# A change to a kernel

A Trainium2 kernel in raw Bass. Each change is traced through the code before it is run; then its result is given, and at the end why.

## The inputs

From the reference program:

~~~python
D_MODEL = 1024
BATCH = 1
SEQ = 1024
DEPTH = 1
DEC_BATCH = 1
DEC_SEQ = 1024
PAST_LEN = 128
D_MIX = D_MODEL
HEAD_DIM = 64
N_Q_HEADS = 8
N_KV_HEADS = 2
D_ATT = N_Q_HEADS * HEAD_DIM
D_KV = N_KV_HEADS * HEAD_DIM
D_LRU = D_MIX - D_ATT
N_LRU_BLOCKS = 8
LRU_BLOCK = D_LRU // N_LRU_BLOCKS
CONV_W = 4
CONV_PAD_LEFT = 2
LRU_C = 8.0
D_IN = D_ATT + 2 * D_KV + 2 * D_LRU
SPLITS = (D_ATT, D_ATT + D_KV, D_ATT + 2 * D_KV, D_ATT + 2 * D_KV + D_LRU)
GRID_W = 64
ROPE_THETA = 10000.0
ROPE_FREQS = HEAD_DIM // 4
Q_BLOCK = 128
N_EXPERTS = 64
TOP_K = 6
N_GROUPS = 8
TOPK_GROUPS = 4
D_EXPERT = 256
D_SHARED = 256
ROUTED_SCALE = 2.5
MOE_BLOCK = 128
N_MOD = 6
EPS = 1e-6
DN_ALPHA = (2.0 * DEPTH) ** 0.25
DN_BETA = (8.0 * DEPTH) ** -0.25
kernel_name = 'hybrid_rglru_gqa_moe_encoder'
~~~

The reference program's inputs, by name, type and shape:

~~~text
x_prompt: float32 [1, 1024, 1024]
x_sample: float32 [1, 1024, 1024]
c_prompt: float32 [1, 1024]
c_sample: float32 [1, 1024]
w_ada: float32 [1, 1024, 6144]
b_ada: float32 [1, 6144]
w_in: float32 [1, 1024, 1792]
q_norm_g: float32 [1, 64]
k_norm_g: float32 [1, 64]
conv_w: float32 [1, 4, 512]
conv_b: float32 [1, 512]
lru_wa: float32 [1, 2, 8, 64, 64]
lru_ba: float32 [1, 2, 512]
lru_wx: float32 [1, 2, 8, 64, 64]
lru_bx: float32 [1, 2, 512]
lru_lambda: float32 [1, 2, 512]
attn_out_g: float32 [1, 512]
lru_out_g: float32 [1, 512]
w_out: float32 [1, 1024, 1024]
ln1_g: float32 [1, 1024]
ln1_b: float32 [1, 1024]
w_router: float32 [1, 1024, 64]
router_bias: float32 [1, 64]
w_exp_in: float32 [1, 64, 1024, 512]
w_exp_out: float32 [1, 64, 256, 1024]
w_sh_in: float32 [1, 1024, 512]
w_sh_out: float32 [1, 256, 1024]
ln2_g: float32 [1, 1024]
ln2_b: float32 [1, 1024]
~~~

## The kernel

This version passes the check below. Parts that the changes do not touch are left out, as marked.

~~~python
from contextlib import ExitStack
import numpy as np
import concourse.bass as bass
from concourse import mybir
F32 = mybir.dt.float32
I32 = mybir.dt.int32
U32 = mybir.dt.uint32
ALU = mybir.AluOpType
ACT = mybir.ActivationFunctionType
AX = mybir.AxisListType
P = 128
D = 1024
KD = D // P
# ... lines 14 to 32 left out
N_EXP = 64
# ... lines 34 to 36 left out
D_E = 256
ROUTED_SCALE = 2.5
GRID_W = 64
RING = 4
HALVES = 2
ROWS = P // HALVES
CUMS = RING + 1 + N_EXP
# ... lines 44 to 55 left out
def front(nc, a, keep, hr, qx, cst, mod_d, lru_d, list_d, acc_d, u2_d, apart):
# ... lines 57 to 62 left out
    W2 = 2 * D
    used = []
    with ExitStack() as ctx:
        sb = lambda n, s, d=F32: ctx.enter_context(nc.sbuf_tensor("fr_" + n, s, d))
        ps = lambda n, s: ctx.enter_context(nc.psum_tensor("fr_" + n, s, F32))
        sem = lambda n: used.append(nc.alloc_semaphore("fr_" + n)) or used[-1]
# ... lines 69 to 71 left out
        xg = sb("xg", [P, 4, D])
# ... lines 73 to 109 left out
        mod2 = t12[:].rearrange("p a f -> p (a f)")[:, 0:D].rearrange("p (q f) -> p q f", q=4)
# ... lines 111 to 164 left out
        def _(sp):
# ... lines 166 to 172 left out
            def features(n):
# ... lines 174 to 178 left out
                sp.dma_start(wf[:, n % 4, :, :], a["w_in"][:, col:col + P].rearrange("(k p) f -> p k f", p=P)).then_inc(wf_in[n % 4], 16)
# ... lines 180 to 183 left out
            def second(n):
# ... lines 185 to 187 left out
                sp.dma_start(w2[:, n % 6, :], a["w_ada"][k * P:(k + 1) * P, W2 + q * D:W2 + (q + 1) * D]).then_inc(w2_in[n % 6], 16)
# ... lines 189 to 200 left out
            for s in range(NB * SLOTS):
# ... lines 202 to 212 left out
                if s == 12:
                    sp.wait_ge(p2_mm, 32)
                    sp.dma_start(wq[:], a["w_in"][:, 0:D_QKV].rearrange("(k p) f -> p k f", p=P)).then_inc(wq_in, 16)
# ... lines 216 to 657 left out
def attention(nc, hr, mod_d, lru_d, acc_d, w_out, chan_gain, qx, keep, lruT, shared, apart):
# ... lines 659 to 665 left out
    with ExitStack() as ctx:
        sb = lambda n, s, d=F32: ctx.enter_context(nc.sbuf_tensor(n, s, d))
        ps = lambda n, s: ctx.enter_context(nc.psum_tensor(n, s, F32))
        sem = lambda n: used.append(nc.alloc_semaphore("at_" + n)) or used[-1]
# ... lines 670 to 714 left out
        def _(sp):
# ... lines 716 to 722 left out
            row = lambda b, n: mod_d[b:b + 1, n * D:(n + 1) * D].partition_broadcast(P)
# ... lines 724 to 843 left out
        def _(pe):
# ... lines 845 to 868 left out
            def values(m, part):
                if part == 0:
                    pe.wait_ge(t0_copied, GQ * (m + 1))
                    pe.wait_ge(t1_copied, GQ * (m + 1))
                    if m:
                        pe.wait_ge(att_ready, m)
                heads, _ = tile_cols(m)
                b = m // 2 // KT
                for k in (2 * part, 2 * part + 1):
                    for g in range(NKV):
                        i = nc.tensor.matmul(pO[g * HD:(g + 1) * HD, heads, :], v[:, b * KT + k, g * HD:(g + 1) * HD],
                                             pT[:, m % 2, k, 2 * g:2 * g + 2, :], start=(k == 0), stop=(k == KT - 1))
                if part == 3:
                    i.then_inc(av_mm, 1)
            def row_sums(m):
                pe.wait_ge(rrb_ready, m + 1)
                if m:
                    pe.wait_ge(rr_copied, m)
                for i in range(2):
                    r = nc.tensor.transpose(pB[:, i * P:(i + 1) * P], rrb[:, i, :, :].rearrange("p g d -> p (g d)"), ident)
                r.then_inc(rr_mm, 1)
            def square_sum(col, src, ready, t, done, copies):
                pe.wait_ge(ready, t + 1)
                if copies:
                    pe.wait_ge(rr_copied, copies)
                nc.tensor.matmul(pB[:, SS + col + t:SS + col + t + 1], src[:], ones[:, 0:1], start=True, stop=True).then_inc(done, 1)
            scores(0)
            scores(1)
            for n in range(END):
                if n < HEADS:
                    transposes(n)
                if n + 2 < HEADS:
                    scores(n + 2)
                if 0 <= n // GQ - 1 < GROUPS:
                    values(n // GQ - 1, n % GQ)
                m = is_group(n, 5)
                if m is not None:
                    row_sums(m)
                t = recurrence_tile(n, 4)
                if t is not None:
                    square_sum(NT, lsum, lsum_ready, t, ssl_mm, turned(n))
                t = is_tile(n, 16)
                if t is not None:
                    square_sum(0, asum, asum_ready, t, ssa_mm, turned(n))
    nc.clear_and_free_semaphores(used)
    nc.all_engine_barrier()
def experts(nc, ctx, u2_d, acc_d, count_d, block_row, left, weights, cst, places_left, own, banks, signals, apart):
    FH = 2 * D_E
    FC = D_E // P
    Q = D // 4
    S = 32
    wi, wo, g2, xg, raw, gidx, w_in, w_out, gathered, raw_in = left
    w_exp_in, w_exp_out = weights
    ident = cst[:, 0, :]
    wsi, wso, sl, hg, hT = places_left
    pL, pA, pY, pH, pG = banks
    tables_out, z_stored, z_ready, u2_stored = signals
    own_in, own_out = own
    sem = lambda n: ctx.enter_context(nc.semaphore("ex_" + n))
    sidx = ctx.enter_context(nc.sbuf_tensor("ex_sidx", [P, 2], I32))
    piece = lambda flat, k, n=1: flat[:, k * 2 * P:(k + n) * 2 * P]
    xT = piece(wsi, 0, 8).rearrange("p (u k t) -> p u k t", u=2, k=KD)
    G, tokf = piece(wsi, 8, 4), piece(wsi, 12)[:, 0:P]
    tok, wgt, second = piece(wsi, 13).bitcast(I32), piece(wsi, 14), piece(wsi, 15)
    y = piece(wso, 8, 8).rearrange("p (u d) -> p u d", u=2)
    spread = piece(wso, 0, 2).rearrange("p (g a j) -> p g a j", g=4, a=4)
    quarter = piece(wso, 4, 4).bitcast(I32).rearrange("p (b g) -> p b g", g=4)
    raw_rows = raw.rearrange("p c t x -> p (c t) x")
    u2_q = u2_d.rearrange("t (a f) -> (t a) f", a=4)
    tokf_ready, spread_ready, entries_mm, spread_mm, entries_ready, quarter_ready = (
        sem("tokf_ready"), sem("spread_ready"), sem("entries_mm"), sem("spread_mm"), sem("entries_ready"), sem("quarter_ready"))
    gidx_ready, sidx_ready, scattered = sem("gidx_ready"), sem("sidx_ready"), sem("scattered")
    y_free = sem("y_free")
    in_ready, out_ready = sem("in_ready"), sem("out_ready")
    in_loaded, out_loaded, gate_ready = sem("in_loaded"), sem("out_loaded"), sem("gate_ready")
    x_turned, h_mm, silu_ready, h_ready, g_mm, g_copied, y_mm, y_ready = (
        sem("x_turned"), sem("h_mm"), sem("silu_ready"), sem("h_ready"), sem("g_mm"), sem("g_copied"), sem("y_mm"), sem("y_ready"))
    MINB, MAXB = T * TOP_K // P, P
    IN_PARTS = ((0, 2), (2, 4), (4, 8))
    def pairs(eng):
        return eng.value_load(count_d[:, CUMS:CUMS + 1], min_val=MINB - 3, max_val=MAXB - 3) // 2
    def sync_part(sp):
        def load_in(r, src):
            sp.dma_start(wi[:, r, :, :], src).then_inc(w_in[r], 16)
        def load_out(r, src):
            sp.dma_start(wo[:, r, :, :], src).then_inc(w_out[r], 16)
        def in_place(r, uses):
            sp.wait_ge(w_in[r], uses * 16)
            sp.sem_inc(in_loaded, 1)
# ... lines 958 to 977 stand in the diff
            if not isinstance(b, int) or b >= 2:
                pool.wait_ge(x_turned, b - 1)
            nc.gpsimd.tensor_copy(gidx[:, u, :], quarter[:, bass.ds(b, 1), :].rearrange("p a g -> p (a g)")).then_inc(gidx_ready, 1)
        def gather(b, u):
            pool.wait_ge(gidx_ready, b + 1)
            passed(pool, apart)
            for g in range(4):
                nc.gpsimd.indirect_dma_start(xg[:, u, g, :], None, u2_q, bass.IndirectOffsetOnAxis(ap=gidx[:, u, g:g + 1].bitcast(U32), axis=0)).then_inc(gathered[u], 16)
        pool.wait_ge(quarter_ready, 1)
        pool.sem_inc(gidx_ready, 1)
        places(1, 1)
        gather(1, 1)
        pool.wait_ge(entries_ready, 2)
        for b in range(2, 4):
            places(b, b - 2)
            gather(b, b - 2)
        for s in range(len(z_stored)):
            pool.wait_ge(z_stored[s], 16 * ((NT - 1 - s) // len(z_stored) + 1))
        pool.wait_ge(tables_out, 32)
        n = pairs(pool)
        def add(b, u, more, last=False):
            nc.gpsimd.tensor_copy(sidx[:, u:u + 1], tok[:, bass.ds(b, 1)]).then_inc(sidx_ready, 1)
            if more:
                places(b + 4, u)
            pool.wait_ge(sidx_ready, b + 1)
            pool.wait_ge(y_ready, b + 2)
            passed(pool, apart)
            nc.gpsimd.indirect_dma_start(acc_d, bass.IndirectOffsetOnAxis(ap=sidx[:, u:u + 1].bitcast(U32), axis=0), y[:, u, :], None,
                                         compute_op=ALU.add).then_inc(scattered, 16)
            if more:
                gather(b + 4, u)
            if not last:
                pool.wait_ge(scattered, b * 16 + 16)
                pool.sem_inc(y_free, 1)
        with pool.Fori(0, n) as t:
            for u in range(2):
                add(t * 2 + u, u, True)
        for j in range(4):
            add(n * 2 + j, j % 2, False, j == 3)
    def scalar_part(act):
        def silu(b):
            act.wait_ge(h_mm, b + 2)
            if not isinstance(b, int):
                act.wait_ge(h_ready, b)
            nc.scalar.activation(sl[:], pH[:, 0:D_E], ACT.Silu).then_inc(silu_ready, 1)
        here, there = act.alloc_register("ex_own_here"), act.alloc_register("ex_own_there")
        def kept(reg):
            return act.snap(reg, min_val=0, max_val=N_EXP - 1)
        def expert_of(b):
            return act.value_load(block_row[1:2, bass.ds(b, 1)], min_val=0, max_val=N_EXP - 1)
        def first_weights(e, parts):
            act.wait_ge(in_loaded, e + 1)
            slot = e % RING
            for k0, k1 in parts:
                nc.scalar.activation(own_in(k0, k1), wi[:, bass.ds(slot, 1), k0:k1, :].rearrange("p a k f -> p (a k f)"), ACT.Copy).then_inc(in_ready, 1)
        def second_weights(e):
            act.wait_ge(out_loaded, e + 1)
            nc.scalar.activation(own_out, wo[:, bass.ds(e % RING, 1), :, :].rearrange("p a c d -> p (a c) d"), ACT.Copy).then_inc(out_ready, 1)
        act.wait_ge(entries_mm, 1)
        nc.scalar.activation(wgt[:, 0:P], pA[:, 1, 0:P], ACT.Copy).then_inc(entries_ready, 1)
        act.wait_ge(tables_out, 32)
        n = pairs(act)
        act.reg_mov(here, expert_of(1))
        for r in range(2):
            act.wait_ge(u2_stored[r], 16 * NT // 2)
        first_weights(kept(here), IN_PARTS)
        silu(0)
        act.wait_ge(out_loaded, 1)
        nc.scalar.activation(own_out, wo[:, 0, :, :], ACT.Copy).then_inc(out_ready, 1)
        def gated_rows(b):
            act.wait_ge(g_mm, b + 1)
            nc.scalar.activation(hT[:], pG[:, 0:FC * P].rearrange("p (c t) -> p c t", t=P), ACT.Copy).then_inc(g_copied, 1)
        with act.Fori(0, n + 1) as t:
            for u in range(2):
                b = t * 2 + u
                gated_rows(b)
                act.reg_mov(there, expert_of(b + 2))
                first_weights(kept(there), IN_PARTS[:2])
                silu(b + 1)
                first_weights(kept(there), IN_PARTS[2:])
# ... lines 1058 to 1072 left out
    def vector_part(dve):
# ... lines 1074 to 1077 left out
        def gate(b):
            dve.wait_ge(silu_ready, b + 1)
            nc.vector.tensor_tensor(hg[:], sl[:], pH[:, D_E:FH], ALU.mult).then_inc(h_ready, 1)
# ... lines 1081 to 1092 left out
        def result(b, u):
            dve.wait_ge(y_ready, b + 1)
            nc.vector.scalar_tensor_tensor(G, g2[:, 1, :], second[:, bass.ds(b, 1)], g2[:, 0, :], ALU.mult, ALU.add).then_inc(gate_ready, 1)
# ... lines 1096 to 1098 left out
            nc.vector.scalar_tensor_tensor(y[:, u, :], pY[:].rearrange("p a f -> p (a f)"), wgt[:, bass.ds(b, 1)], G, ALU.mult, ALU.mult).then_inc(y_ready, 1)
# ... lines 1100 to 1109 left out
    def tensor_part(pe):
# ... lines 1111 to 1122 left out
        def expert_of(b):
            return pe.value_load(block_row[0:1, bass.ds(b, 1)], min_val=0, max_val=N_EXP - 1)
# ... lines 1125 to 1134 left out
        def first_block():
            pe.wait_ge(in_loaded, 1)
            pe.wait_ge(x_turned, 1)
            for k in range(KD):
                m = nc.tensor.matmul(pH[:], xT[:, 0, k, :], wi[:, 0, k, :], start=(k == 0), stop=(k == KD - 1))
            m.then_inc(h_mm, 1)
        def first(b, u, e):
# ... lines 1142 to 1144 left out
            slot = e % RING
            for p, (k0, k1) in enumerate(IN_PARTS):
# ... lines 1147 to 1149 left out
                for k in range(k0, k1):
                    nc.tensor.matmul(pH[low, :], xT[:, u, k, low], wi[:, bass.ds(slot, 1), k, :].rearrange("p a f -> p (a f)"), start=(k == 0), stop=(k == KD - 1))
# ... lines 1152 to 1158 left out
        def second(b):
# ... lines 1160 to 1164 left out
            slot = e % RING
            for h in range(2):
                cols = slice(h * 512, (h + 1) * 512)
                for c in range(FC):
                    nc.tensor.matmul(pY[low, h, :], hT[:, c, low], wo[:, bass.ds(slot, 1), c, cols].rearrange("p a d -> p (a d)"), start=(c == 0), stop=(c == FC - 1))
# ... lines 1170 to 1186 left out
def output(nc, ctx, acc_d, count_d, ln2_rows, y_d, places_left, added, apart):
    ring, ln, xt, half, small, others = places_left
    pairs, MAXB, scattered, h_mm = added
    sem = lambda n: ctx.enter_context(nc.semaphore("out_" + n))
    z = ring[:].rearrange("p r k f -> p (r k f)").rearrange("p (t d) -> p t d", d=D)
    junk = xt[:, 0:2, :]
    z_other = [flat[:, k * D:(k + 1) * D] for flat in others for k in range(flat.shape[1] // D)]
# ... lines 1194 to 1197 left out
    def sync_part(sp):
        blocks = sp.value_load(count_d[:, RING + N_EXP:RING + N_EXP + 1], min_val=T * TOP_K // P, max_val=MAXB)
# ... lines 1200 to 1216 left out
    def scalar_part(act):
        def mean(t):
# ... lines 1219 to 1221 left out
            nc.scalar.activation(junk[:, 0, :], z[:, t, :], ACT.Copy, scale=-1.0 / D, accum_out=nmu[:, t:t + 1]).then_inc(mean_ready, 1)
# ... lines 1223 to 1230 left out
    def vector_part(dve):
# ... lines 1232 to 1234 left out
        def variance(t):
            dve.wait_ge(squared, t + 1)
            nc.vector.tensor_scalar(ve[:, t:t + 1], sqs[:, t:t + 1], 1.0 / D, EPS, ALU.mult, ALU.add).then_inc(var_ready, 1)
# ... lines 1238 to 1251 left out
def mixing(nc, x, mod_d, w_out, weights, shared, keep, qx, lruT, u2_d, route, left, exp_weights, result, apart):
    wo, cg, cst, grow, mrow, rms = shared
    w_router, w_sh_in, w_sh_out, router_bias, ln1_rows, iota_d, token, quad_d = weights
    list_d, acc_d, count_d, block_d = route
    first_w, second_w, gates, xg, raw, gidx, w_in_exp, w_out_exp, gathered, raw_in = left
    GQ = NQ // NKV
    NX = 3
    FC = D_E // P
    KT = NT // NB
    LATE = NT - 4
    with ExitStack() as ctx:
        sb = lambda n, s, d=F32: ctx.enter_context(nc.sbuf_tensor(n, s, d))
        ps = lambda n, s: ctx.enter_context(nc.psum_tensor(n, s, F32))
        sem = lambda n: ctx.enter_context(nc.semaphore("mx_" + n))
        wsi, wso = sb("mx_wsi", [P, KD, 2 * D_E + N_EXP]), sb("mx_wso", [P, NB, D_E // P, D])
        rb, ln, iota, tokf = sb("mx_rb", [P, N_EXP]), sb("mx_ln", [P, 2, D]), sb("mx_iota", [P, N_EXP]), sb("mx_tokf", [P, 1])
        attT, stg, ut = keep[0], keep[1][:].rearrange("p b g t -> p b (g t)"), keep[2][:].rearrange("p (s n) d -> p s (n d)", s=2)
        xt = sb("mx_x", [P, NX, D])
        uT_last = qx[:].rearrange("p a i t -> p (a i) t")
        sl = sb("mx_silu", [P, D_E])
        hg = sb("mx_h", [P, D_E])
        hT = sb("mx_hT", [P, FC, P])
        g2 = sb("mx_g2", [P, D])
# ... lines 1275 to 1310 left out
        rows = lambda i: xt[:, i % NX, :] if i < NT - 1 else g2[:]
        in_ln = lambda k: ln[:, 0, k * D_E:(k + 1) * D_E]
        silu_of = lambda i: in_ln(i - NT + 2) if NT - 2 <= i < NT else sl[:]
        gated_of = lambda i: in_ln(i - NT + 4) if NT - 2 <= i < NT else hg[:]
        bank_of = lambda i: pA[:, i - NT + 2, :] if NT - 2 <= i < NT else pH[:]
        result_of = lambda i: pL if i == NT - 1 else pU
        block_row = junk[0:HALVES, 1, 0:2, :].rearrange("p a e -> p (a e)").bitcast(I32)
        R1, R2, V1, V2 = range(4)
        UP, LOG, RNK = 0, D_E, D_E + N_EXP
        FIRST = N_EXP + D_E
        once, x_in, stg_in, wo_folded = sem("once"), [sem(f"x_in{s}") for s in range(NX)], [sem("stg_in0"), sem("stg_in1")], sem("wo_folded")
        grow_in, tokf_in, ln_in, w_in, r_in = sem("grow_in"), sem("tokf_in"), sem("ln_in"), sem("w_in"), sem("r_in")
        pl_mm, pa_mm, l_added, a_added = sem("pl_mm"), sem("pa_mm"), sem("l_added"), sem("a_added")
        var1, rstd1, x1_ready, z_stored, var2, rstd2, u2_ready, u2_stored = (
            sem("var1"), sem("rstd1"), sem("x1_ready"), [sem(f"z_stored{s}") for s in range(NX)], sem("var2"), sem("rstd2"), sem("u2_ready"),
            [sem("u2_stored0"), sem("u2_stored1")])
        up_mm, ut_mm, ut_copied, h_mm, silu_ready, h_ready, ht_mm, ht_copied = (sem("up_mm"), sem("ut_mm"), sem("ut_copied"), sem("h_mm"), sem("silu_ready"), sem("h_ready"),
                                                                        sem("ht_mm"), sem("ht_copied"))
        log_mm, ez_ready, y_mm, z_ready, g2_in, wso_folded = sem("log_mm"), sem("ez_ready"), sem("y_mm"), sem("z_ready"), sem("g2_in"), sem("wso_folded")
        m_ready, rank_mm, slots_ready, listed = sem("m_ready"), sem("rank_mm"), sem("slots_ready"), [sem("listed0"), sem("listed1")]
        count_mm, tables_ready, tables_out, steps, tok0_ready = sem("count_mm"), sem("tables_ready"), sem("tables_out"), sem("dve_steps"), sem("tok0_ready")
        blocks_mm, rms_ready = sem("blocks_mm"), sem("rms_ready")
        gate_in, gate_diff, ids_in, gidx_ready = sem("gate_in"), sem("gate_diff"), sem("ids_in"), sem("gidx_ready")
        qT_flat = keep[0][:].rearrange("p i t -> p (i t)")
        wsi_flat, wso_flat = wsi[:].rearrange("p k f -> p (k f)"), wso[:].rearrange("p b c d -> p (b c d)")
        in_places = keep[2][:].rearrange("p n d -> p (n d)"), ln[:].rearrange("p a d -> p (a d)")
        own_in = lambda k0, k1: in_places[k0 // 4][:, k0 % 4 * 512:(k0 % 4 + k1 - k0) * 512]
        (exp_sync, exp_pool, exp_act, exp_places, exp_dve, exp_pe), added = experts(nc, ctx, u2_d, acc_d, count_d, block_row, left, exp_weights, cst, (wsi_flat, wso_flat, sl, hg, hT), (own_in, mrow[:, 1, :, :]),
                                                               (pL, pA, pU, pH, pB), (tables_out, z_stored, z_ready, u2_stored), apart)
        out_sync, out_pool, out_act, out_dve = output(nc, ctx, acc_d, count_d, *result, (left[0], ln, xt, half[:, 0:1], oh[:].rearrange("p k e -> p (k e)"), (qT_flat, wsi_flat, wso_flat)), added, apart)
        block = ctx.enter_context(nc.Block())
        @block.sync
        def _(sp):
            def load_x(t):
                if t == NT - 1:
                    sp.wait_ge(wso_folded, NB * FC)
                elif t >= NX:
                    sp.wait_ge(z_stored[t % NX], 16 * (t // NX))
                sp.dma_start(rows(t), x[t * P:(t + 1) * P, :]).then_inc(x_in[t % NX], 16)
            def load_wo(c):
                if c >= 2:
                    sp.wait_ge(wo_folded, c - 1)
                sp.dma_start(stg[:, c % 2, :], w_out[:, 1 - c // GQ, c % GQ, :]).then_inc(stg_in[c % 2], 16)
            def store_z(t):
                sp.wait_ge(z_ready, t + 1)
                sp.dma_start(acc_d[t * P:(t + 1) * P, :], rows(t)).then_inc(z_stored[t % NX], 16)
            sp.dma_start(tokf[:], token).then_inc(tokf_in, 16)
            sp.dma_start(quad[:], quad_d).then_inc(tokf_in, 16)
            load_x(0)
            sp.dma_start(ln[:], ln1_rows.partition_broadcast(P)).then_inc(ln_in, 16)
            load_x(1)
            sp.dma_start(wsi[:, :, N_EXP:], w_sh_in.rearrange("(k p) f -> p k f", p=P)).then_inc(w_in, 16)
            gate2 = lambda b: mod_d[b:b + 1, 5 * D:6 * D].partition_broadcast(P)
            for b in range(NB):
                sp.dma_start(wso[:, b, :, :], w_sh_out.rearrange("(c p) d -> p c d", p=P)).then_inc(w_in, 16)
            sp.dma_start(g2[:], gate2(0)).then_inc(g2_in, 16)
            for dst, src in ((wsi[:, :, 0:N_EXP], w_router), (rb[:], router_bias.partition_broadcast(P)), (iota[:], iota_d.partition_broadcast(P))):
                sp.dma_start(dst, src).then_inc(r_in, 16)
            load_x(2)
            sp.dma_start(grow[:], mod_d[1:2, 2 * D:3 * D].partition_broadcast(P)).then_inc(grow_in, 16)
            load_wo(0)
            load_wo(1)
            for i in range(NT):
                if i == 1:
                    sp.wait_ge(wso_folded, FC)
                    sp.dma_start(g2[:], gate2(1)).then_inc(g2_in, 16)
                if i == KT - 1:
                    for c in range(2, 6):
                        load_wo(c)
                if 2 <= i <= LATE + 1:
                    store_z(i - 2)
                if i >= 2 and i + 1 < NT:
                    load_x(i + 1)
                sp.wait_ge(u2_ready, i + 1)
                sp.dma_start(u2_d[i * P:(i + 1) * P, :], ut[:, i % 2, :]).then_inc(u2_stored[i % 2], 16)
                if i == KT - 1:
                    load_wo(6)
                    load_wo(7)
                if i == KT:
                    for b in range(NB):
                        sp.dma_start(gates[:, b, :], gate2(b)).then_inc(gate_in, 16)
            sp.wait_ge(pl_mm, NT)
            sp.wait_ge(pa_mm, NT)
            sp.dma_start(first_w[:, 0, :, :], exp_weights[0][0].rearrange("(k p) f -> p k f", p=P)).then_inc(w_in_exp[0], 16)
            sp.dma_start(second_w[:, 0, :, :], exp_weights[1][0].rearrange("(c p) d -> p c d", p=P)).then_inc(w_out_exp[0], 16)
            for r in range(2):
                sp.wait_ge(listed[r], 16 * TOP_K * NT // 2)
            for q in range(4):
                sp.dma_start(ids[32 * q:32 * q + 32, :].unsqueeze(2), list_d[0:P, 0:1].rearrange("(g j) c -> j g c", g=4), allow_slow_non_contiguous=True).then_inc(ids_in, 16)
            sp.wait_ge(tables_ready, 5)
            sp.dma_start(count_d, cumi[0:1, :]).then_inc(tables_out, 16)
            sp.dma_start(block_d[:, 0:HALVES * P].rearrange("a (c p) -> (a c) p", p=P), block_row).then_inc(tables_out, 16)
            for t in range(LATE, NT):
                store_z(t)
            sp.wait_ge(h_mm, NT)
            sp.wait_ge(tables_out, 32)
            exp_sync(sp)
            out_sync(sp)
        @block.gpsimd
        def _(pool):
            nc.gpsimd.memset(half[:], -0.5).then_inc(once, 1)
            nc.gpsimd.memset(Msum[:], 0.0).then_inc(once, 1)
            nc.gpsimd.memset(cumi[:], 0).then_inc(once, 1)
            pool.wait_ge(once, 3)
            nc.gpsimd.tensor_tensor(rms[:], rms[:], half[:], ALU.pow).then_inc(rms_ready, 1)
            for i in range(NT + 2):
                if i < NT:
                    pool.wait_ge(var1, i + 1)
                    nc.gpsimd.tensor_tensor(sm[:, R1:R1 + 1], sm[:, V1:V1 + 1], half[:, 0:1], ALU.pow).then_inc(rstd1, 1)
                    pool.wait_ge(var2, i + 1)
                    nc.gpsimd.tensor_tensor(sm[:, R2:R2 + 1], sm[:, V2:V2 + 1], half[:, 0:1], ALU.pow).then_inc(rstd2, 1)
                if i >= 2:
                    pool.wait_ge(slots_ready, i - 1)
                    passed(pool, apart)
                    r = i % 2
                    for k in range(TOP_K):
                        nc.gpsimd.indirect_dma_start(list_d, bass.IndirectOffsetOnAxis(ap=slots[:, r, k:k + 1].bitcast(U32), axis=0),
                                                     entry[:, r, k, :], None).then_inc(listed[r], 16)
            for r in range(2):
                pool.wait_ge(listed[r], 16 * TOP_K * NT // 2)
            pool.wait_ge(tables_ready, 1)
            passed(pool, apart)
            for c in range(HALVES):
                nc.gpsimd.indirect_dma_start(raw[:, c, :, :].rearrange("p t c -> p (t c)"), None, list_d.rearrange("(b t) c -> b (t c)", t=ROWS),
                                             bass.IndirectOffsetOnAxis(ap=blk[:, c:c + 1].bitcast(U32), axis=0)).then_inc(raw_in, 16)
            for r in range(2):
                pool.wait_ge(u2_stored[r], 16 * NT // 2)
            pool.wait_ge(gidx_ready, 1)
            passed(pool, apart)
            for g in range(4):
                nc.gpsimd.indirect_dma_start(xg[:, 0, g, :], None, u2_d.rearrange("t (a f) -> (t a) f", a=4),
                                             bass.IndirectOffsetOnAxis(ap=gidx[:, 0, g:g + 1].bitcast(U32), axis=0)).then_inc(gathered[0], 16)
            exp_pool(pool)
            out_pool(pool)
        @block.scalar
        def _(act):
            def silu_table():
                nc.scalar.activation(dummy[:], cst[:, 0, 0:1], ACT.Silu)
            def turned(i):
                act.wait_ge(ut_mm, i)
                if 1 < i <= LATE + 1:
                    act.wait_ge(up_mm, i - 1)
                elif i > 1:
                    act.wait_ge(log_mm, i - 1 - LATE)
                if LATE < i < NT:
                    for a in range(2):
                        c = nc.scalar.activation(late_cols(i, a), pU[:, a, :].rearrange("p (k t) -> p k t", t=P), ACT.Copy)
                    c.then_inc(ut_copied, 1)
                else:
                    nc.scalar.activation(uT_last, pU[:].rearrange("p a (k t) -> p (a k) t", t=P), ACT.Copy).then_inc(ut_copied, 1)
            def silu(i):
                act.wait_ge(h_mm, i)
                if i == NT - 2:
                    act.wait_ge(x1_ready, NT)
                elif i == NT:
                    act.wait_ge(h_ready, LATE + 1)
                elif 1 < i < NT - 2:
                    act.wait_ge(h_ready, i - 1)
                nc.scalar.activation(silu_of(i), bank_of(i)[:, N_EXP:FIRST] if i <= LATE else bank_of(i)[:, 0:D_E], ACT.Silu).then_inc(silu_ready, 1)
            def gated_rows(i):
                act.wait_ge(ht_mm, i)
                if i > 1:
                    act.wait_ge(y_mm, i - 1)
                nc.scalar.activation(hT[:], bank_of(i)[:, 0:FC * P].rearrange("p (c t) -> p c t", t=P), ACT.Copy).then_inc(ht_copied, 1)
            def scores(i, logits):
                if i <= LATE:
                    act.wait_ge(h_mm, i)
# ... lines 1478 to 1504 left out
        def _(dve):
# ... lines 1506 to 1526 left out
            def fold_shared(b):
                if b == 0:
                    dve.wait_ge(w_in, 48)
# ... lines 1530 to 1564 left out
            def gate(i):
                dve.wait_ge(silu_ready, i + 1)
                up = bank_of(i + 1)[:, D_E:2 * D_E]
                if i < LATE:
                    dve.wait_ge(up_mm, i + 1)
                    up = pB[:, UP:UP + D_E]
# ... lines 1571 to 1624 left out
            def tables():
# ... lines 1626 to 1654 left out
                nc.vector.tensor_copy(cumi[:, RING + 1:RING + 1 + N_EXP], done).then_inc(tables_ready, 1)
# ... lines 1656 to 1701 left out
        def _(pe):
# ... lines 1703 to 1711 left out
            def project(out, which, src, i, h):
                for j in range(GQ):
                    m = nc.tensor.matmul(out[:, h, :], src[:, j, i * P:(i + 1) * P], wo[:, which, j, h * 512:(h + 1) * 512],
# ... lines 1715 to 1724 left out
            def shared_in(i, k0=0, k1=KD):
# ... lines 1726 to 1731 left out
                else:
                    pe.wait_ge(w_in, 48)
                    pe.wait_ge(r_in, 48)
                if i <= LATE:
# ... lines 1736 to 1742 left out
                    for k in range(KD):
                        m = nc.tensor.matmul(pB[:, UP:UP + D_E], uT(i, k), wsi[:, k, FIRST:], start=(k == 0), stop=(k == KD - 1))
# ... lines 1745 to 1813 left out
                    lru_half(i + 1, 1)
            shared_in(LATE + 1)
            turn(NT)
            pe.wait_ge(ut_copied, NT)
            pe.wait_ge(l_added, NT)
            logits(NT, pL[:, 0, 0:N_EXP])
            gated(LATE + 1)
            shared_out(LATE + 1)
            rank(NT - 1, NT - 1)
            shared_in(LATE + 2)
            shared_in(LATE + 3, 0, KD // 2)
            rank(NT, NT)
            nc.tensor.matmul(pL[:, 1, 0:N_EXP], ones, M[:], start=True, stop=False)
            nc.tensor.matmul(pL[:, 1, 0:N_EXP], ones, Msum[:], start=False, stop=True).then_inc(count_mm, 1)
            shared_in(LATE + 3, KD // 2, KD)
            shared_in(NT)
            block_experts()
            for i in range(LATE + 2, NT + 1):
                gated(i)
                shared_out(i)
            exp_pe(pe)
def program(nc, a, scratch, y_d):
    mod_d = scratch("s_mod", (NB, N_MOD * D), F32)
    lru_d = scratch("s_lru", (D_LRU, T), F32)
    u2_d, acc_d = scratch("s_u2", (T + P, D), F32), scratch("s_acc", (HALVES * (T + P), D), F32)
    list_d = scratch("s_list", (N_EXP * T + P, 2), I32)
    count_d, block_d = scratch("s_count", (1, CUMS + 1), I32), scratch("s_block", (1, HALVES * P), I32)
    shared = ExitStack()
    apart = shared.enter_context(nc.semaphore("apart"))
    with ExitStack() as ctx:
        sb = lambda n, s, d=F32: ctx.enter_context(nc.sbuf_tensor(n, s, d))
        keep = qT, kT, v = (sb("qT", [P, NQ // NKV, T]), sb("kT", [P, NB, NKV, SEQ // 2]), sb("v", [P, NT, NKV * HD]))
        qx, cst = sb("qx", [P, 2, NQ // NKV, P]), sb("mx_cst", [P, 3, P])
        hr = sb("head_rms", [P, NT, NH])
        front(nc, a, keep, hr, qx, cst, mod_d, lru_d, list_d, acc_d, u2_d, apart)
        ring = sb("ring", [P, RING, KD, 2 * D_E])
        part = lambda k, inner: ring[:, 2 * k:2 * k + 2, :, :].rearrange("p a k f -> p (a k f)").rearrange("p (w f) -> p w f", w=inner)
        wo = part(0, 2).rearrange("p w (i d) -> p w i d", d=D)
        lruT = part(1, KL)
        cg, grow, mrow, rms = (sb("mx_cg", [P, 2, NQ // NKV]), sb("mx_grow", [P, D]), sb("mx_mrow", [P, NB, 2, D]), sb("mx_rms", [P, 2 * NT]))
        attention(nc, hr, mod_d, lru_d, acc_d, a["w_out"], a["chan_gain"], qx, keep, lruT, (wo, cg, cst, grow, mrow, rms), apart)
        rows = (a["w_router"], a["w_sh_in"], a["w_sh_out"], a["router_bias"], a["ln1"], a["iota"], a["token"], a["quad"])
        first_w, second_w = ring, qT[:].rearrange("p r (c d) -> p r c d", d=D)
        gates, xg = mrow[:, 0, :, :], kT[:].rearrange("p b g t -> p (b g t)").rearrange("p (u g f) -> p u g f", u=2, g=4)
        raw = grow[:, 0:2 * P].bitcast(I32).rearrange("p (c t x) -> p c t x", c=HALVES, x=2)
        gidx = sb("ex_gidx", [P, 2, 4], I32)
        w_in = [shared.enter_context(nc.semaphore(f"ex_w_in{r}")) for r in range(RING)]
        w_out = [shared.enter_context(nc.semaphore(f"ex_w_out{r}")) for r in range(RING)]
        gathered, raw_in = [shared.enter_context(nc.semaphore(f"ex_gathered{u}")) for u in range(2)], shared.enter_context(nc.semaphore("ex_raw_in"))
        left = (first_w, second_w, gates, xg, raw, gidx, w_in, w_out, gathered, raw_in)
        weights = (a["w_exp_in"], a["w_exp_out"])
        mixing(nc, a["x"], mod_d, a["w_out"], rows, (wo, cg, cst, grow, mrow, rms), keep, qx, lruT, u2_d, (list_d, acc_d, count_d, block_d), left, weights, (a["ln2"], y_d), apart)
    shared.close()
def rope_tables():
    t = np.arange(SEQ)
    inv = np.float32(10000.0) ** (-np.arange(ROPE_FREQS, dtype=np.float32) / ROPE_FREQS)
    ang = np.stack([(t // GRID_W)[:, None] * inv, (t % GRID_W)[:, None] * inv], axis=1).astype(np.float32)
    cos = np.repeat(np.cos(ang)[:, :, None], 2, axis=2).reshape(SEQ, HD)
    sin = np.stack([-np.sin(ang), np.sin(ang)], axis=2).reshape(SEQ, HD)
    return np.ascontiguousarray(np.stack([cos, sin], 1).reshape(SEQ // P, P, 2, HD).transpose(1, 0, 2, 3).astype(np.float32))
def layout(i):
    w = {k: np.asarray(v)[0] for k, v in i.items() if not k.startswith(("x_", "c_"))}
    G = NQ // NKV
    gate_w = np.zeros((KL, P, 4, P), np.float32)
    for c in range(KL):
        for d in range(2):
            for g, name in enumerate(("lru_wa", "lru_wx")):
                for s in range(2):
                    gate_w[c, 64 * s:64 * s + 64, 2 * d + g, 64 * s:64 * s + 64] = w[name][d, 2 * c + s]
    per_chan = lambda a: a.reshape(-1, KL, P).transpose(1, 2, 0)
    out = {
        "x": np.concatenate([np.asarray(i["x_prompt"]), np.asarray(i["x_sample"])], 0).reshape(T, D),
        "cT": np.concatenate([np.asarray(i["c_prompt"]), np.asarray(i["c_sample"])], 0).reshape(NB, KD, P).transpose(2, 1, 0),
        "w_ada": w["w_ada"], "b_ada": w["b_ada"].reshape(1, -1), "b_cols": w["b_ada"][:2 * D].reshape(2 * KD, P).T, "w_in": w["w_in"],
        "qk_gain": np.concatenate([np.tile(w["q_norm_g"], NQ), np.tile(w["k_norm_g"], NKV)]),
        "gate_w": gate_w,
        "chan": np.concatenate([per_chan(w["conv_w"]), per_chan(w["conv_b"][None]), per_chan(w["lru_ba"]), per_chan(w["lru_bx"]),
                                per_chan(w["lru_lambda"])], 2),
        "chan_gain": np.stack([w["attn_out_g"].reshape(NKV, G, HD).transpose(0, 2, 1).reshape(P, G), w["lru_out_g"].reshape(KL, P).T], 1),
        "w_out": np.stack([w["w_out"][:D_ATT].reshape(NKV, G, HD, D).transpose(0, 2, 1, 3).reshape(P, G, D),
                           w["w_out"][D_ATT:].reshape(KL, P, D).transpose(1, 0, 2)], 1),
        "w_router": w["w_router"].reshape(KD, P, N_EXP).transpose(1, 0, 2), "router_bias": w["router_bias"],
        "ln1": np.stack([w["ln1_g"], w["ln1_b"]]), "ln2": np.stack([w["ln2_g"], w["ln2_b"]]),
        "w_exp_in": w["w_exp_in"].reshape(N_EXP, 4, KD, 32, 2 * D_E).transpose(0, 2, 1, 3, 4).reshape(N_EXP, D, 2 * D_E), "w_exp_out": w["w_exp_out"], "w_sh_in": w["w_sh_in"], "w_sh_out": w["w_sh_out"],
        "rope": rope_tables(),
        "consts": np.stack([np.eye(P), np.triu(np.ones((P, P)), 1), np.ones((P, P))], 1).astype(np.float32),
        "iota": np.arange(N_EXP, dtype=np.float32), "token": np.arange(P, dtype=np.float32).reshape(P, 1),
        "quad": (np.arange(P) // 32).astype(np.float32).reshape(P, 1),
    }
    return {k: np.ascontiguousarray(v) for k, v in out.items()}
def kernel(**inputs):
    import concourse.bacc as bacc
    from concourse.bass_utils import run_bass_kernel_spmd
    nc = bacc.Bacc("TRN2", target_bir_lowering=False, num_devices=1)
    arrays = {"in_" + k: v for k, v in layout(inputs).items()}
    args = {k[3:]: nc.dram_tensor(k, v.shape, mybir.dt.from_np(v.dtype), kind="ExternalInput").ap() for k, v in arrays.items()}
    y = nc.dram_tensor("y", (T, D), F32, kind="ExternalOutput").ap()
    program(nc, args, lambda n, s, d: nc.dram_tensor(n, s, d, kind="Internal").ap(), y)
    got = run_bass_kernel_spmd(nc, [arrays], core_ids=[0]).results[0]["y"]
    return got[:SEQ].reshape(1, SEQ, D), got[SEQ:].reshape(1, SEQ, D)
~~~

## The check

Each version is built for the chip and then run in the instruction-level simulator with its race detector on. The run must end, and the outputs must be finite and agree with the reference within bounds. A version can fail by a data race, a semaphore race, a deadlock, NaN or inf, wrong values, a read of memory that it has not written, or a refusal by the build. The simulator fills memory that was never written with NaN and refuses most reads of bytes that still belong to an earlier tile.

## Change 1, to the kernel above

~~~diff
--- before.py
+++ after.py
@@ -958,20 +958,20 @@
         def out_place(r, uses):
             sp.wait_ge(w_out[r], uses * 16)
             sp.sem_inc(out_loaded, 1)
-        in_place(0, 1)
         for r in range(1, RING):
             load_in(r, w_exp_in[r].rearrange("(k p) f -> p k f", p=P))
+            load_out(r, w_exp_out[r].rearrange("(c p) d -> p c d", p=P))
+            in_place(r - 1, 1)
             out_place(r - 1, 1)
-            load_out(r, w_exp_out[r].rearrange("(c p) d -> p c d", p=P))
-            in_place(r, 1)
         with sp.Fori(1, N_EXP // RING) as q:
             for r in range(RING):
                 done = sp.value_load(count_d[:, bass.ds(q * RING + (r + 1), 1)], min_val=0, max_val=MAXB)
                 sp.wait_ge(y_mm, done + 1)
                 load_in(r, w_exp_in[bass.ds(q * RING + r, 1)].rearrange("a (k p) f -> p (a k) f", p=P))
+                load_out(r, w_exp_out[bass.ds(q * RING + r, 1)].rearrange("a (c p) d -> p (a c) d", p=P))
+                in_place((r - 1) % RING, q + 1 if r else q)
                 out_place((r - 1) % RING, q + 1 if r else q)
-                load_out(r, w_exp_out[bass.ds(q * RING + r, 1)].rearrange("a (c p) d -> p (a c) d", p=P))
-                in_place(r, q + 1)
+        in_place(RING - 1, N_EXP // RING)
         out_place(RING - 1, N_EXP // RING)
     def gpsimd_part(pool):
         def places(b, u):
~~~

### Trace

1. Hunk by hunk.
- Prologue: `in_place(0, 1)` goes. Each r in 1..3 now issues `load_in(r)` and `load_out(r)`, then runs `in_place(r - 1, 1)` and `out_place(r - 1, 1)`.
- Fori body: after the `y_mm` wait both loads are issued, then `in_place((r - 1) % RING, q + 1 if r else q)` and the unchanged `out_place`. `in_place(r, q + 1)` goes.
- Tail: `in_place(RING - 1, N_EXP // RING)` is added.
- Touched: ring slots of `wi` and `wo`, `w_in[r]`, `w_out[r]`, `in_loaded`, `out_loaded`. Shapes are unchanged.

2. Do the increments still match the experts? Prologue r=1,2,3 signals in 0,1,2. In the loop, q=1, r=0 waits `w_in[3]` at 16 and signals expert 3; r=1 waits `w_in[0]` at 32 and signals expert 4. At q=8, r=2, `w_in[1]` is awaited at 144 for expert 33. At q=15, r=3, `w_in[2]` at 256 signals expert 62; the tail waits `w_in[3]` at 256 and signals 63. `in_loaded` totals 64, in expert order.

3. Can two DMAs in flight share one semaphore? Expert e=4q+r loads slot r. The previous load of that slot, e-4, was awaited when e-3 was handled. The delayed case is slot 3: q=1, r=0 awaits expert 3 at 16, before r=3 loads expert 7. Per slot, one input load is outstanding, so a full count means that load landed, as the Trainium skill's DMA page requires (one semaphore per in-flight slot). The same holds for `w_out`.

4. Does the earlier `load_out(r)` overwrite live bytes? In the prologue slots 1..3 of `wo` receive their first expert weights. They live over `qT`, and mixing already waited `pl_mm` and `pa_mm` at NT before its slot-0 load. Moving the load past a wait on slot r-1 removes no protection of slot r. In the loop, `sp.wait_ge(y_mm, done + 1)` still stands before both loads, and `done` reads index e+1 = RING+1+(e-4), the cumulative block count through the old occupant. The `out_place` wait that used to intervene concerned slot r-1 only.

5. Does the later signal close a cycle? At the `y_mm` wait for expert e, the old code had signalled inputs through e-1; the new code has signalled them through e-2. Output signals reach e-2 in both. For q=1, r=0: SP waits for expert 0's blocks with `in_loaded` = 3, where it used to be 4.

6. How far ahead do consumers look? ACT runs `gated_rows(b)`, then `first_weights` for `expert_of(b + 2)`, then `silu(b + 1)`. Let B be the last block holding e-4. Second(B) needs `gated_rows(B)`, after ACT's iteration B-1, which copied weights for block B+1. So inputs for block B+1 must be signalled; block B+2 is requested only after `gated_rows(B)`. PE's exact interleaving is in omitted lines.

7. Which expert can block B+1 hold? `ROWS` = 64, so a block has two halves. If e-4 ends in the high half of B, B+1 spans the next two halves: at most e-3 and e-2 if neither is empty. If e-4 ends in the low half, B+1's high half is the third following one; it is e-1 only when e-3 and e-2 take one half each, at most 64 tokens apiece. That would be a cycle: SP waits `y_mm`, ACT waits `in_loaded` = e. Mean load is 2048*6/64 = 192 tokens, three halves, so two adjacent such experts are unusual. The router data are not printed, so this remains conditional.

8. Is `done + 1` one block further than step 7 takes it? `silu(0)` waits `h_mm` 2 while `first_block` adds only 1, and `add(0)` waits `y_ready` 2 while `result(0)` waits 1. Those two counters carry an initial one. That `y_mm` does too is an inference; its increments are omitted. Without it, block B+2 would be needed, raising the risk: e-3 and e-2 together would need five halves.

9. Tail: blocks of expert 63 need `in_loaded` = 64. After the last `y_mm` wait (expert 59's blocks), SP signals 62, then 63 with no compute wait. No stall arises there. Slice and dtype operands match the old calls.

10. Weighing: counts, slot reuse and per-slot semaphores hold. The riskiest point is the one-expert delay in `in_loaded`; ACT's two-block lookahead reaches only e-2 at mean loads, and `sp.wait_ge(y_mm, done + 1)` still guards the overwrite. A pass is forecast, with a hang on skewed routing as the main alternative.

Verdict before the run: it passes the check (chance of passing: 72 in 100).

### Result

The version deadlocked.

~~~text
DeadlockException: Deadlock detected!
simulate(): machine quiescent with 6 timeline(s) still parked — deadlock:
  Core 0: DVE waits for ACT, ACT waits for SP, SP waits for PE, PE waits for DVE.
  The program has branches, so an instruction said to be still to come may never run.
  Core 0: DVE is stuck at I-12912 (TensorTensor, kernel.py:1080): ex_silu_ready (Sem186) is 28 and must be >= 29. ACT I-10748 (Activation, kernel.py:1022) adds 1 on each pass of its loop, and ACT is stuck in that loop at I-14793; 2 more instructions would add to it.
  Core 0: ACT is stuck at I-14793 (FusedRegOps, just before kernel.py:1032): ex_in_loaded (Sem181) is 18 and must be >= 19. SP I-9509 (EventSemaphore, just before kernel.py:968) adds 1 on each pass of its loop, and SP is stuck in that loop at I-14752; 4 more instructions would add to it.
  Core 0: SP is stuck at I-14752 (FusedRegOps, just before kernel.py:952): ex_y_mm (Sem190) is 29 and must be >= 30. PE I-14367 (Matmult, kernel.py:1170) adds 1 on each pass of its loop, and PE is stuck in that loop at I-14820; 3 more instructions would add to it.
  Core 0: PE is stuck at I-14820 (FusedRegOps, just before kernel.py:1151): ex_h_ready (Sem187) is 28 and must be >= 29. DVE I-12885 (TensorTensor, kernel.py:1080) adds 1 on each pass of its loop, and DVE is stuck in that loop at I-12912; 2 more instructions would add to it.
  ... the rest is left out
~~~

## Trying a fix

Step 7 found this cycle. SP's `ex_in_loaded` 18 places it at e = 19, waiting for expert 15's blocks (`ex_y_mm` 29 of 30); ACT needs 19, so expert 18's inputs. The loop must signal expert e before the next `y_mm` wait, and expert 3 before the first.

~~~diff
--- before.py
+++ after.py
@@ -964,4 +964,5 @@
             in_place(r - 1, 1)
             out_place(r - 1, 1)
+        in_place(RING - 1, 1)
         with sp.Fori(1, N_EXP // RING) as q:
             for r in range(RING):
@@ -970,7 +971,6 @@
                 load_in(r, w_exp_in[bass.ds(q * RING + r, 1)].rearrange("a (k p) f -> p (a k) f", p=P))
                 load_out(r, w_exp_out[bass.ds(q * RING + r, 1)].rearrange("a (c p) d -> p (a c) d", p=P))
-                in_place((r - 1) % RING, q + 1 if r else q)
                 out_place((r - 1) % RING, q + 1 if r else q)
-        in_place(RING - 1, N_EXP // RING)
+                in_place(r, q + 1)
         out_place(RING - 1, N_EXP // RING)
     def gpsimd_part(pool):
~~~

Inputs are again signalled through e-1, and outputs through e-2, at every `y_mm` wait, as in the passing version. `in_loaded` still totals 3 + 1 + 60 = 64, in expert order. Both loads stay ahead of the waits on them, and each slot's semaphore is awaited before its next load. The remaining risk is a reader of `wo` that relied on the later `load_out`; the unchanged `y_mm` wait makes that unlikely. Chance of passing: 94 in 100.

The patched version passed the check.

The pass confirms that signalling inputs through e-1 removes this hang; it was not run on a chip. It cures the fault for these loads. It gives up the one-expert delay of the input wait in the loop but keeps `load_out` issued ahead of both waits. The code around the readers of `wo` is partly left out, so for them the run is the evidence. The added `in_place(RING - 1, 1)` mends the prologue, though no run tested it alone. An empty expert could still put expert e in the requested block, as before the change, unless the left-out code that builds the block tables prevents it; the pass covers only the routing of the checked inputs.

## Why change 1 failed

A signal must not sit behind a wait that needs it. The rule comes from the code and the message. Before the change, `in_place(r, q + 1)` closed each visit, so the next `y_mm` wait began with inputs signalled through e-1, the furthest expert that the next block can hold when e-3, e-2 and e-1 all have rows. These are plain semaphore waits, so a chip would stall on the same counts (not run).

The trace in hindsight. Steps 5 to 7 found the mechanism, and step 7 stated one arrangement that closes the cycle. The message shows expert 18 requested before expert 15's blocks were done, but not how many rows experts 16 and 17 had. The error was to call such a pair "unusual" from a mean of 192 tokens and to let step 10 rest on "at mean loads". Nothing printed bounds an expert's load from below, and one bad neighbourhood among the 60 visits of the loop stops the run.

Step 7 touched on empty experts ("if neither is empty") but did not follow that case.

The comparison that shows the risk beforehand is with the old `in_place(r, q + 1)`: the change removes the one expert of lead that two 64-row halves per block can demand.

To carry over. When a change delays a "loaded" signal past a wait on the consumer, compute the furthest item the consumer may request before that wait is met, using the smallest group sizes the data allow and not the mean.
